# A change to a kernel

A Trainium2 kernel in Tile. Each change is traced through the code before it is run; then its result is given, and at the end why.

## The inputs

From the reference program:

~~~python
D_MODEL = 1024
BATCH = 1
SEQ = 256
DEPTH = 1
CTX_LEN = 256
GRID_W = 64
EPS = 1e-6
ATT_HEADS = 8
ATT_KV_HEADS = 2
ATT_GROUP = ATT_HEADS // ATT_KV_HEADS
HEAD_DIM = 128
ROPE_PAIRS_PER_AXIS = HEAD_DIM // 4
ROPE_THETA = 10000.0
Q_BLOCK = 128
GLA_HEADS = 4
GLA_DK = 64
GLA_DV = 128
GLA_RANK = 16
GLA_TAU = 16.0
GLA_CHUNK = 64
HY_WIDTH = 512
HY_ORDER = 2
HY_BANDS = 16
HY_EMB = 1 + 2 * HY_BANDS
HY_FFN = 64
HY_DECAY_SLOW = -math.log(1e-2) / 1.5
HY_DECAY_FAST = -math.log(1e-2) / 0.3
N_EXPERTS = 16
N_GROUPS = 4
EXPERTS_PER_GROUP = N_EXPERTS // N_GROUPS
TOP_K = 2
D_EXPERT = 512
N_BRANCH = 3
ATT_Q_W = ATT_HEADS * HEAD_DIM
ATT_KV_W = ATT_KV_HEADS * HEAD_DIM
GLA_K_W = GLA_HEADS * GLA_DK
GLA_V_W = GLA_HEADS * GLA_DV
KV_SPLITS = (ATT_KV_W, ATT_KV_W, GLA_K_W, GLA_V_W, 2 * GLA_RANK)
REST_SPLITS = (ATT_Q_W, GLA_K_W, GLA_V_W, 3 * HY_WIDTH, N_BRANCH * D_MODEL)
N_KV_COLS = sum(KV_SPLITS)
N_IN = N_KV_COLS + sum(REST_SPLITS)
DEPTH_2 = 2
PLE_DIM = 256
def setup_inputs(seed=0):
    out = dict(first_inputs(seed))
    for name, value in second_inputs(seed + 1).items():
        if name != "x":
            out[name + "_2"] = value
    return out
def setup_inputs(seed=0):
    import zlib
    import numpy as np
    out = dict(_drawn_inputs(seed))
    spreads = {}
    factors = {'q_norm_g': 8.0,
     'k_norm_g': 8.0,
     'gla_ba': 8.0,
     'gla_norm_g': 5.134,
     'hy_conv_b': 4.454,
     'hy_pos_b1': 8.0,
     'hy_sin_freq': 8.0,
     'hy_pos_b2': 5.719,
     'hy_decay': 2.85,
     'ab_q_norm_2': 8.0,
     'ab_kv_norm_2': 8.0,
     'c_subln_2': 8.0,
     'ffn_conv_b_2': 8.0}
    for name, (base, spread) in spreads.items():
        noise = np.random.default_rng([zlib.crc32(name.encode()), seed]).standard_normal(out[name].shape)
        drawn = base * np.exp(spread * noise) if base else spread * noise
        out[name] = jnp.asarray(drawn.astype(out[name].dtype))
    for name, factor in factors.items():
        out[name] = (out[name] * factor).astype(out[name].dtype)
    return out
~~~

## The kernel

This version passes the check below. Parts that the changes do not touch are left out, as marked.

~~~python
import math
from contextlib import ExitStack
import numpy as np
import concourse.bass as bass
import concourse.tile as tile
from concourse import mybir
F32 = mybir.dt.float32
F32R = mybir.dt.float32r
I32 = mybir.dt.int32
AF = mybir.ActivationFunctionType
OP = mybir.AluOpType
AX = mybir.AxisListType.X
PSUM = bass.MemoryType.PSUM
N = 256
D = 1024
CAP = 64
N_EXP = 16
ALPHA = 4 ** 0.25
LAMBDA_INIT = 0.8 - 0.6 * math.exp(-0.3)
FF = 2816
CGROUPS = {
    "base": "ident ones pick up ones16 slots prio invf_a invf_b",
    "gla": "incl_f incl_b suf_f suf_b low ind",
    "rope": "cos2 sin2",
    "fwd": "fwd",
    "zt": "zt ntn",
    "inv": "inv",
    "win": "lnc",
}
def shape_constants():
    f32 = np.float32
    s = np.arange(128)[:, None]
    t = np.arange(128)[None, :]
    same = (s // 64) == (t // 64)
    sixteenth = f32(1 / 16)
    one = {}
    one["ident"] = np.eye(128)
    one["incl_f"] = (s <= t) & same
    one["incl_b"] = (s >= t) & same
    one["suf_f"] = (s > t) & same
    one["suf_b"] = (s < t) & same
    one["low"] = s > t
    one["up"] = s < t
    one["ones"] = np.ones((128, 128))
    one["pick"] = np.tile(s % 32 == 0, (1, 128))
    one["ind"] = (np.arange(128)[:, None] // 64) == np.arange(2)[None, :]
# ... lines 47 to 53 stand in the diff
    inv = (f32(10000.0) ** (-np.arange(32, dtype=f32) / f32(32))).astype(f32)
    ang = np.concatenate([(tok // 64).astype(f32)[:, None] * inv, (tok % 64).astype(f32)[:, None] * inv], 1)
    cos, sin = np.cos(ang), np.sin(ang)
    c2 = np.concatenate([cos, cos], 1).reshape(2, 128, 128)
    s2 = np.concatenate([-sin, sin], 1).reshape(2, 128, 128)
    one["cos2"] = c2.transpose(1, 0, 2).reshape(128, 256)
    one["sin2"] = s2.transpose(1, 0, 2).reshape(128, 256)
# ... lines 61 to 65 left out
    one["fwd"] = fwd.transpose(1, 0, 2).reshape(128, 1024)
# ... lines 67 to 71 left out
    one["inv"] = inv_t.transpose(1, 0, 2).reshape(128, 1024)
    tf = np.arange(256, dtype=f32)
# ... lines 74 to 78 left out
    one["zt"] = zt
    for nm, rot in (("invf_a", 16), ("invf_b", 32)):
        e = np.arange(0, rot, 2, dtype=f32) / f32(rot)
        one[nm] = np.tile((f32(1) / (f32(500000.0) ** e).astype(f32)).astype(f32)[None, :], (128, 1))
# ... lines 83 to 87 left out
    one["lnc"] = lnc.transpose(1, 0, 2).reshape(128, 512)
    cols, groups, at, n = {}, {}, [], 0
    for g, names in CGROUPS.items():
        start = n
        for k in names.split():
            v = np.asarray(one[k], dtype=f32)
            cols[k] = (g, slice(n - start, n - start + v.shape[1]))
            at.append(v)
# ... lines 96 to 106 left out
def lay_out(I):
# ... lines 108 to 112 left out
    eo = np.concatenate([np.arange(0, 128, 2), np.arange(1, 128, 2)])
# ... lines 114 to 127 left out
    wg, wu, wd = (I["moe_w_" + k][0] for k in ("gate", "up", "down"))
    out["moe_gu"] = np.concatenate([pack(np.concatenate([wg[e], wu[e]], 1), 2, 1024) for e in range(N_EXP)], 0)
    out["moe_down"] = np.concatenate([pack(wd[e], 2, 1024) for e in range(N_EXP)], 0)
# ... lines 131 to 159 left out
    out["par"] = np.ascontiguousarray(np.concatenate([par[k] for k, _ in PAR], 1))
# ... lines 161 to 166 left out
    og = np.concatenate([np.arange(1, 128, 2), np.arange(0, 128, 2)])
# ... lines 168 to 191 left out
def stream_order():
    o = []
    def add(name, lo, hi, kt, cols, cut="k"):
        for i in range(lo, hi):
            o.append((name, i, kt, cols, cut))
# ... lines 197 to 203 left out
    for b in range(3):
# ... lines 205 to 210 left out
                add("w_gog", 0, 2, 4, 512)
        if b == 0:
            add("w_hyu", 0, 6, 8, 256, "c")
            add("w_br_att", 0, 4, 8, 256, "c")
        else:
            for j in range(2):
                add("w_br_gla" if b == 1 else "w_br_hy", j, j + 1, 4, 512, "c")
# ... lines 218 to 228 stand in the diff
    add("ab_kv", 0, 1, 2, 1024)
    add("ab_out", 0, 4, 2, 1024, "c")
    for i in range(2):
        if i:
            for n in range(4):
                add("c_qk", 2 * n, 2 * n + 2, 4, 512)
                add("c_v", n, n + 1, 8, 256)
            add("c_out", 0, 4, 2, 1024, "c")
        add(f"ple_proj{i}", 0, 1, 2, 1024)
        for j in range(11):
            add(f"ffn_gate{i}", j, j + 1, 8, 256, "c")
            add(f"ffn_up{i}", j, j + 1, 8, 256, "c")
            if j in range(1, 9):
                add(f"ffn_down{i}", j - 1, j, 2, 1024)
        add(f"ffn_down{i}", 8, 11, 2, 1024)
        add(f"ple_gate{i}", 0, 4, 4, 512)
    return o
BUFS = {"u8": 19, "u4": 8, "u2": 6, "u1": 3, "uh": 4, "us": 7}
RAW = {None: 3, "mod1": 8, "moe_gu": 9, "moe_down": 9}
RAW_MOE = 15
PIECES = {"k": 2, "c": 2, "3": 3, "": 1}
AHEAD = {None: 3}
NEAR = 4
class Clocked:
    now = {"P": 0.0, "S": 0.0, "V": 0.0}
    there, last, table = {}, 0.0, None
    def __init__(self, engine, kind):
        self.engine, self.kind = engine, kind
    def __getattr__(self, name):
# ... lines 258 to 260 left out
        def call(*args, **kw):
# ... lines 262 to 267 left out
            else:
# ... lines 269 to 271 left out
                if k == "S" and args[2] not in (Clocked.table, AF.Copy, AF.Identity, AF.Square, AF.Abs):
# ... lines 273 to 285 left out
class Side:
    def __init__(self):
        self.jobs = []
    def add(self, gen):
        self.jobs.append([gen, max(Clocked.now["S"], Clocked.now["V"]) + 0.15])
        return gen
    def step(self):
# ... lines 293 to 295 left out
        if wait is self:
            self.jobs.pop(0)
# ... lines 298 to 301 left out
    def tick(self):
        if self.jobs and Clocked.now["P"] >= self.jobs[0][1]:
            self.step()
    def finish(self, g):
        while any(j[0] is g for j in self.jobs):
            self.step()
def program(ctx, tc, A, out, dump=None):
# ... lines 309 to 311 left out
    sb = ctx.enter_context(tc.tile_pool(name="sb", bufs=1))
    pp = ctx.enter_context(tc.tile_pool(name="pp", bufs=8, space=PSUM))
    V, S, G, P = nc.vector, nc.scalar, nc.gpsimd, nc.tensor
    V, S, P = Clocked(V, "V"), Clocked(S, "S"), Clocked(P, "P")
    Clocked.now.update(P=0.0, S=0.0, V=0.0)
    Clocked.there.clear()
    uid = [0]
    def T(shape, name, dt=F32, tag=None):
        n = 4
        for s in shape[1:]:
            n *= s
        if tag is None:
            for t, lim in (("us", 128), ("uh", 512), ("u1", 1024), ("u2", 2048), ("u4", 4096), ("u8", 8192)):
                if n <= lim:
                    tag = t
                    break
        uid[0] += 1
        t = sb.tile(list(shape), dt, tag=tag, bufs=BUFS.get(tag, 1), name=f"{name}{uid[0]}")
        return t
    def T2(shape, name):
        n = 4 * math.prod(shape[1:])
        if n > 4096:
            return T(shape, name + "H", F32R), T(shape, name + "L", F32R)
        t = T([shape[0], 2, *shape[1:]], name, F32R)
        return t[:, 0], t[:, 1]
    def PS(name="ps"):
        uid[0] += 1
        t = pp.tile([128, 512], F32, tag="ps", bufs=8, name=f"{name}{uid[0]}")
        return t
    def mm3(ps, aH, aL, bH, bL, start, stop):
        P.matmul(ps, aH, bH, start=start, stop=False)
        P.matmul(ps, aH, bL, start=False, stop=False)
        P.matmul(ps, aL, bH, start=False, stop=stop)
    def split(h, l, src):
        S.activation(h, src, AF.Copy)
        V.tensor_tensor(l, src, h, op=OP.subtract)
    def bcast(ap, cols):
        return bass.AP(tensor=ap.tensor, offset=ap.offset, ap=[[0, 128], [1, cols]])
    def rsqrt(v, n, tag="us"):
# ... lines 351 to 353 left out
        for _ in range(3):
# ... lines 355 to 358 left out
    def rsqrt1(v, eps):
        w, y, a = (T([128, 1], "rs") for _ in range(3))
        V.tensor_scalar(w, v, eps, -0.5, op0=OP.add, op1=OP.mult)
        V.tensor_scalar(y.bitcast(I32), w.bitcast(I32), -0.5, 519526879.0, op0=OP.mult, op1=OP.add)
        for _ in range(3):
# ... lines 364 to 367 left out
    pieces = [(i, u) for i, o in enumerate(order) for u in range(PIECES.get(o[4], 1))]
    raws, halves = {}, {}
    pos = {"raw": 0, "split": 0, "take": 0}
    def load(depth=None):
        at = order[pieces[min(pos["take"], len(pieces) - 1)][0]][0]
        while pos["raw"] < len(order):
            i = pos["raw"]
            name, b, kt, cols, _ = order[i]
            if len(raws) >= (depth or (RAW_MOE if at[:3] == name[:3] == "moe" else RAW.get(at, RAW[None]))):
                break
            t = T([128, kt, cols], "raw", tag="u8")
# ... lines 379 to 381 left out
    def stream(depth=0):
        load()
        here = pieces[min(pos["take"], len(pieces) - 1)][0]
        depth = depth or AHEAD.get(order[here][0], AHEAD[None])
        while pos["split"] < len(pieces) and len(halves) <= depth:
            i, u = pieces[pos["split"]]
# ... lines 388 to 390 left out
            if cut is not None:
# ... lines 392 to 399 left out
                halves[i, u] = T2(list(w.shape), "w")
                split(*halves[i, u], w)
                if u == n - 1:
                    raws.pop(i)
                    load()
            pos["split"] += 1
    def take(name, b, u=0):
        i, v = pieces[pos["take"]]
        assert order[i][:2] == (name, b) and u == v, (order[i], v, name, b, u)
        stream()
        pos["take"] += 1
        return halves.pop((i, u)) if order[i][4] is not None else raws.pop(i)
    side = Side()
    def lin_tok(name, first, nk, xs, mts, cols, evac, sub=None, cut=2, hold=0, ready=None):
        ps = {m: PS() for m in mts}
        at, n, kept = 0, nk * cut, []
        def go(m, w, at, last):
# ... lines 417 to 423 left out
            side.tick()
        for i in range(n):
            w = take(name, first + i // cut, i % cut)
# ... lines 427 to 430 left out
            if i < hold:
                kept.append((w, at))
# ... lines 433 to 440 left out
    def lin_two(name, xs, evac, ready):
        ps = {(n, m): PS() for n in range(2) for m in range(2)}
        for part in ((0, 1, 2, 3, 4, 5), (6, 7)):
            kept = []
            for m in range(2):
                for j, i in enumerate(part):
                    n, u = divmod(i, 4)
                    if m == 0:
                        kept.append(take(name, 2 * n + u // 2, u % 2))
# ... lines 450 to 463 left out
    def feat_block(name, b, x, per=1):
        for u in range(2):
            wh, wl = take(name, b, u)
            for j in range(per):
# ... lines 468 to 471 left out
                side.tick()
                if g % 2:
                    yield ps
    cg = {}
    def load_consts(g, eng):
        sp = CSPAN[g]
        t = T([128, sp.stop - sp.start], "c_" + g, tag="c_base" if g == "base" else None)
        eng.dma_start(t, A["cdata"][:, sp])
        cg[g] = t
    def C(name):
        g, sl = CCOLS[name]
        return cg[g][:, sl]
    par = T([128, NPAR], "par", tag="par")
    S.dma_start(par, A["par"])
    load_consts("base", S)
    load_consts("zt", S)
    xc = []
    for name in ("x", "ctx"):
        t = T([128, 2, D], name)
        nc.sync.dma_start(t, A[name].rearrange("(m p) d -> p m d", p=128))
        xc.append(t)
    load_consts("fwd", S)
# ... lines 494 to 502 left out
    ident = C("ident")
# ... lines 504 to 513 left out
        V.tensor_scalar(k, k, magic, None, op0=OP.subtract)
# ... lines 515 to 519 left out
    def hy_filters():
# ... lines 521 to 533 left out
        hid = None
        for i, w in enumerate((w1, w2)):
# ... lines 536 to 542 left out
            hid = T([64, 256], "hid")
# ... lines 544 to 574 left out
        ps = PS()
# ... lines 576 to 604 left out
        for w, src, base in ((0, E_, 0), (1, O_, 256)):
# ... lines 606 to 625 left out
    for i, src in enumerate(xc):
# ... lines 627 to 632 left out
    for i, src in enumerate(xc):
# ... lines 634 to 637 left out
    for src in xc:
# ... lines 639 to 694 left out
    def attention():
# ... lines 696 to 719 left out
        for m in range(2):
            src = aq[:, m].rearrange("p (h d) -> p h d", h=8)
# ... lines 722 to 740 left out
        for m in range(4):
            src = kv[:, m, :256].rearrange("p (h d) -> p h d", h=2)
# ... lines 743 to 779 left out
        def turn(h):
            pt = pts[h] = T([128, 4, 2, 128], "pT")
            for m in range(2):
                ps = PS()
                e, _ = probs.pop((h, m))
# ... lines 785 to 827 left out
    ps = PS()
# ... lines 829 to 832 left out
    def gla():
        load_consts("gla", S)
        gain = T([128, 128], "gain", tag="uh")
        S.dma_start(gain, bcast(A["gla_g"], 128))
        wa = T([33, 512], "wa", tag="u2")
# ... lines 838 to 843 left out
        yield 6.0
        las = T([128, 2, 2, 512], "la")
        for i in (2, 3, 0, 1):
# ... lines 847 to 853 left out
            if i == 3:
                yield
        la, cla = las[:, 0], las[:, 1]
        yield
        kw = T([128, 2, 512], "kw")
        for i in range(2):
            ps = PS()
            P.matmul(ps[:, :256], C("low"), cla[:, i, :256], start=True, stop=i == 1)
            if i == 0:
                P.matmul(ps[:, :256], C("ones16"), cla[:, 1, :256], start=False, stop=True)
            P.matmul(ps[:, 256:], C("up"), cla[:, i, 256:], start=True, stop=i == 0)
            if i == 1:
                P.matmul(ps[:, 256:], C("ones16"), cla[:, 0, 256:], start=False, stop=True)
# ... lines 867 to 869 left out
        ps = PS()
        for i in range(2):
            for dp in range(4):
                c = (i * 4 + dp) * 2
                P.matmul(ps[:, c:c + 2], la[:, i, dp * 128:dp * 128 + 128], C("ind"), start=True, stop=True)
        dec = T([128, 2, 4, 2], "gdec")
        S.activation(dec.rearrange("p i d c -> p (i d c)"), ps[:, :16], AF.Exp)
        yield
        states = {}
        for d in range(2):
# ... lines 880 to 886 left out
            S.activation(Sf.rearrange("p a c -> p (a c)"), ps, AF.Copy)
        attb = T([128, 2, 4, 128], "att")
        V.memset(attb, 0.0)
        yield
# ... lines 891 to 895 left out
        def direction(d):
            w = "fb"[d]
            for i in ((0, 1), (1, 0))[d]:
                cols = slice(d * 256, d * 256 + 256)
                ps = PS()
                P.matmul(ps[:, :256], C("incl_" + w), la[:, i, cols], start=True, stop=True)
                P.matmul(ps[:, 256:], C("suf_" + w), la[:, i, cols], start=True, stop=True)
# ... lines 903 to 911 left out
                yield
                ps = PS()
                for z in range(2):
                    for p in range(2):
                        P.transpose(ps[:, (2 * z + p) * 128:(2 * z + p) * 128 + 128], qk[:, z, p * 128:p * 128 + 128], ident)
                qkT = T([128, 2, 2, 128], "qkT")
                S.activation(qkT.rearrange("p z a t -> p (z a t)"), ps, AF.Copy)
# ... lines 919 to 928 left out
                yield
# ... lines 930 to 937 left out
                for n, r in enumerate(order):
# ... lines 939 to 945 left out
                    yield
# ... lines 947 to 956 left out
        while both:
            both = [g for g in both if next(g, g) is not g]
            yield
        while "gog" not in st:
            yield
# ... lines 962 to 965 left out
        yH, yL = T2([128, 4, 256], "yg")
        st["ygla"] = (yH, yL)
        ys = []
        for h in range(2):
# ... lines 970 to 980 left out
            ys.append(y)
        yield
        for h2 in range(2):
            ps = PS()
            for a in range(2):
                for i in range(2):
                    P.transpose(ps[:, a * 256 + i * 128:a * 256 + i * 128 + 128], ys[a][:, 2 * i + h2], ident)
            split(yH[:, 2 * h2:2 * h2 + 2], yL[:, 2 * h2:2 * h2 + 2], ps.rearrange("p (a t) -> p a t", a=2))
        dump("yglaH", yH)
        dump("yglaL", yL)
    glj = gla()
    def gate_cols():
        gog = T([128, 2, 512], "gog")
        lin_tok("w_gog", 0, 2, xs_of(hs[0]), range(2), 512, lambda m, ps: S.activation(gog[:, m], ps, AF.Copy))
        st["gog"] = gog
    def hyena_cols():
# ... lines 997 to 999 left out
        for b in range(6):
# ... lines 1001 to 1008 left out
            side.tick()
        st["uc"] = uc
    def hyena():
        while "uc" not in st:
            yield
        load_consts("fwd", S)
        load_consts("inv", S)
        yield 6.0
        fH, fL = T2([128, 2, 512], "fwd")
        split(fH, fL, C("fwd").rearrange("p (m f) -> p m f", m=2))
        invH, invL = T2([128, 4, 256], "inv")
        split(invH, invL, C("inv").rearrange("p (k t) -> p k t", k=4))
        zH, zL = T2([128, 2, 512], "z")
        x1 = T([128, 2, 512], "x1t")
        for m in range(2):
            ps = PS()
            for c in range(4):
                P.transpose(ps[:, c * 128:c * 128 + 128], st["uc"][2][:, c, m * 128:m * 128 + 128], ident)
            split(zH[:, m], zL[:, m], ps)
            ps = PS()
            for c in range(4):
                P.transpose(ps[:, c * 128:c * 128 + 128], st["uc"][0][:, c, m * 128:m * 128 + 128], ident)
            S.activation(x1[:, m], ps, AF.Copy)
        yield
        for o in range(2):
            YH, YL = T2([128, 4, 512], "Y")
            sp = st["spec"][o]
            sC, sD = sp[:, 0], sp[:, 1]
            for ft in range(2):
# ... lines 1038 to 1052 left out
                split(YH[:, ft], YL[:, ft], a)
                split(YH[:, 2 + ft], YL[:, 2 + ft], c)
                yield
            if o == 0:
                zH, zL = T2([128, 2, 512], "z")
                for m in range(2):
# ... lines 1059 to 1064 left out
                    split(zH[:, m], zL[:, m], z)
                yield
            else:
                yH, yL = T2([128, 4, 256], "yh")
                st["yhy"] = (yH, yL)
                for c2 in range(2):
# ... lines 1071 to 1074 left out
                            mm3(ps[:, a * 256:a * 256 + 256], YH[:, k, c], YL[:, k, c], invH[:, k], invL[:, k], k == 0, k == 3)
                    y = T([128, 2, 256], "yt")
                    V.tensor_tensor(y, ps.rearrange("p (a t) -> p a t", a=2), st["uc"][1][:, 2 * c2:2 * c2 + 2], op=OP.mult)
                    split(yH[:, 2 * c2:2 * c2 + 2], yL[:, 2 * c2:2 * c2 + 2], y)
        dump("yhyH", yH)
        dump("yhyL", yL)
    side.finish(hyf)
    hyj = hyena()
    glj = side.add(glj)
    hyj = side.add(hyj)
    acc2, mod2 = {}, []
    def mod_block(i):
        mod_spread()
        hf, k = divmod(i, 8)
        w = take("mod2", i)
        if k == 0:
            acc2[hf] = PS("mod")
        mod_rows(w, k, acc2[hf])
        if k == 4:
            st["bm"] = bm = T([128, 512], "bm")
# ... lines 1095 to 1097 left out
        if k == 7:
            bm = st["bm"]
            V.tensor_tensor(bm, acc2.pop(hf), bm, op=OP.add)
    def mod_spread():
        if "bm" in st and not acc2:
            r = st.pop("bm")
            ps = [PS() for _ in range(4)]
            for j in range(4):
                P.matmul(ps[j], C("pick")[32 * j:32 * j + 32], r[32 * j:32 * j + 32], start=True, stop=True)
            for q in range(2):
                t = T([128, D], "mod2")
                for n in range(2):
                    S.activation(t[:, n * 512:n * 512 + 512], ps[2 * q + n], AF.Copy)
                mod2.append(t)
    msum = mH = mL = None
    n_mod = 0
    for b, br in ((2, "att"), (1, "gla"), (0, "hy")):
        g = T([128, 8, 256], "gate")
        for j in range(4):
            ps, = feat_block("w_brg", 4 * b + j, by_k(hs[0]))
            S.activation(g[:, 2 * j:2 * j + 2], ps.rearrange("p (a t) -> p a t", a=2), AF.Copy)
# ... lines 1119 to 1121 left out
            side.tick()
# ... lines 1123 to 1127 left out
        side.finish({"att": att, "gla": glj, "hy": hyj}[br])
        y = st["y" + br]
        ys = y.__getitem__ if br == "att" else by_k(y)
        if br == "hy":
            mH, mL = T2([128, 8, 256], "m")
        per = 2 if br == "att" else 4
        for i in range(8 // per):
            for j, ps in enumerate(feat_block("w_br_" + br, i, ys, per // 2)):
# ... lines 1136 to 1140 left out
                if br == "hy":
                    split(mH[:, c], mL[:, c], msum[:, c])
            side.tick()
            if br != "att":
                for _ in range(2):
# ... lines 1146 to 1150 left out
    def lin_sq(name, xs, evac, before=()):
        ps = {(m, n): PS() for m in range(2) for n in range(2)}
        kept = []
        def go(m, n, q, w):
# ... lines 1155 to 1157 left out
            side.tick()
        for q in range(4):
            if q in before:
                before[q]()
            if q == 2 and "prepare" in st:
                st.pop("prepare")()
            for n in range(2):
                w = (n, q, take(name, q, n))
                go(0, *w)
                if q > 0:
                    kept.append(w)
# ... lines 1169 to 1183 left out
        V.scalar_tensor_tensor(mod2[2], mod2[2], 1.0, g2n, op0=OP.add, op1=OP.mult)
# ... lines 1185 to 1187 left out
    h2H, h2L = T2([128, 2, D], "h2")
    h2T = T([128, 8, 256], "h2T")
    h2s = {}
    def ev_out(m, ps):
        gate1, shift2, scale2, _ = mod2
# ... lines 1193 to 1203 left out
        V.tensor_tensor(h, h, shift2, op=OP.add)
        h2s[m] = h
    lin_sq("w_out", xs_of((mH, mL)), ev_out, {1: spread})
    gate2 = mod2[3]
# ... lines 1208 to 1211 left out
    for m in range(2):
        c = slice(m * 128, m * 128 + 128)
        for k4 in range(2):
            ps = PS()
            for k in range(4):
                P.transpose(ps[:, k * 128:k * 128 + 128], h2s[m][:, (4 * k4 + k) * 128:(4 * k4 + k) * 128 + 128], ident)
            S.activation(h2T[:, 4 * k4:4 * k4 + 4, c], ps.rearrange("p (k t) -> p k t", k=4), AF.Copy)
        for k in range(8):
            P.matmul(psr[:, m * 16:m * 16 + 16], h2T[:, k, c], rw[:, k], start=m + k == 0, stop=m == 1 and k == 7)
    E3 = [128, 2, N_EXP]
    def R(shape, name):
        return T(shape, name, tag="us")
    sc = R(E3, "scores")
    S.activation(sc.rearrange("p m e -> p (m e)"), psr[:, :32], AF.Tanh, scale=0.5)
    for m in range(2):
        S.activation(h2H[:, m], h2s[m], AF.Copy)
    V.tensor_scalar(sc, sc, 0.5, 0.5, op0=OP.mult, op1=OP.add)
# ... lines 1229 to 1236 left out
    V.tensor_reduce(gs, pr, axis=AX, op=OP.max)
    def first_max(v, n, prio):
        shape = [128, 2, n]
        mx = R([128, 2], "fm")
        V.tensor_reduce(mx, v, axis=AX, op=OP.max)
        p = R(shape, "fp")
        V.tensor_tensor(p, v, mx.unsqueeze(2).to_broadcast(shape), op=OP.is_equal)
        V.tensor_tensor(p, p, prio.unsqueeze(1).to_broadcast(shape), op=OP.mult)
        V.tensor_reduce(mx, p, axis=AX, op=OP.max)
        V.tensor_tensor(p, p, mx.unsqueeze(2).to_broadcast(shape), op=OP.is_equal)
        return p
    big = 3.0e38
    grp = first_max(gs.rearrange("p (m g) -> p m g", g=4), 4, C("prio")[:, 12:16])
    ing = R(E3, "ing")
    V.tensor_copy(ing.rearrange("p m (g e) -> p (m g) e", e=4), grp.rearrange("p m g -> p (m g)").unsqueeze(2).to_broadcast([128, 8, 4]))
    V.tensor_tensor(sel, sel, ing, op=OP.mult)
    V.tensor_scalar(ing, ing, big, -big, op0=OP.mult, op1=OP.add)
    V.tensor_tensor(sel, sel, ing, op=OP.add)
    oh1 = first_max(sel, N_EXP, C("prio"))
    V.scalar_tensor_tensor(sel, oh1, -big, sel, op0=OP.mult, op1=OP.add)
    oh2 = first_max(sel, N_EXP, C("prio"))
    mask, gates = R(E3, "mask"), R(E3, "gates")
    V.tensor_tensor(mask, oh1, oh2, op=OP.add)
    V.tensor_tensor(gates, mask, sc, op=OP.mult)
    den = R([128, 2], "den")
    V.tensor_reduce(den, gates, axis=AX, op=OP.add)
    V.reciprocal(den, den)
    V.tensor_tensor(gates, gates, den.unsqueeze(2).to_broadcast(E3), op=OP.mult)
    dump("gates", gates)
    ps = PS()
    P.matmul(ps[:, 0:16], C("up"), mask[:, 0], start=True, stop=True)
    P.matmul(ps[:, 16:32], C("up"), mask[:, 1], start=True, stop=False)
    P.matmul(ps[:, 16:32], C("ones16"), mask[:, 0], start=False, stop=True)
    P.matmul(ps[:, 32:48], C("ones"), mask[:, 0], start=True, stop=False)
    P.matmul(ps[:, 32:48], C("ones"), mask[:, 1], start=False, stop=True)
    rank = R(E3, "rank")
    V.tensor_copy(rank.rearrange("p m e -> p (m e)"), ps[:, :32])
    most = R([128, 1], "most")
    V.tensor_reduce(most, ps[:, 32:48], axis=AX, op=OP.max)
    most_i = T([128, 1], "mosti", I32, tag="us")
# ... lines 1277 to 1280 left out
    with tc.If(full > CAP):
        fw = [T([128, 1024], "full") for _ in range(3)]
        gu = {(q, m): PS("full") for q in range(2) for m in range(2)}
        fps = [PS("full") for _ in range(2)]
        hfs, hts = ([T([128, 512], "full") for _ in range(2)] for _ in range(2))
        turn = [0]
        for e in range(N_EXP):
# ... lines 1288 to 1297 left out
            for m in range(2):
# ... lines 1299 to 1301 left out
                V.tensor_scalar(hf, hf, gates[:, m, e:e + 1], None, op0=OP.mult)
                for k in range(4):
                    P.transpose(ps[:, k * 128:k * 128 + 128], hf[:, k * 128:k * 128 + 128], ident)
                S.activation(ht, ps, AF.Copy)
            for k in range(4):
                w = fetch("down", 4 * e + k)
# ... lines 1308 to 1310 left out
            for m in range(2):
                for n in range(2):
                    o = x1[:, m, n * 512:n * 512 + 512]
                    V.tensor_tensor(hfs[m], gu[n, m], gate2[:, n * 512:n * 512 + 512], op=OP.mult)
                    V.tensor_tensor(o, o, hfs[m], op=OP.add)
    keep = R([128, 1], "keep")
    V.tensor_scalar(keep, most, float(CAP), None, op0=OP.is_le)
    V.tensor_scalar(gates, gates, keep, None, op0=OP.mult)
    pa = [[PS("pa") for _ in range(2)] for _ in range(2)]
# ... lines 1320 to 1335 stand in the diff
            ps = PS()
            for k in range(4):
# ... lines 1338 to 1361 stand in the diff
    for w, n in (("a", 8), ("b", 16)):
        ang = T([128, 2, n], "ang", tag="us")
        for m in range(2):
            V.tensor_scalar(ang[:, m], C("invf_" + w), posf[:, m:m + 1], None, op0=OP.mult)
        af = ang.rearrange("p m n -> p (m n)")
        k = T([128, 2 * n], "rk", tag="us")
        magic = 12582912.0
        V.tensor_scalar(k, af, 1 / (2 * math.pi), magic, op0=OP.mult, op1=OP.add)
        V.tensor_scalar(k, k, magic, None, op0=OP.subtract)
# ... lines 1371 to 1373 left out
        c2, s2 = T([128, 2, 2, n], "c2", tag="uh"), T([128, 2, 2, n], "s2", tag="uh")
# ... lines 1375 to 1382 left out
    pr = T([128, 2, 64], "lamp", tag="u1")
    lp = lp.rearrange("p (a b d) -> p a b d", a=2, b=2)
    V.tensor_tensor(pr, lp[:, :, 0], lp[:, :, 1], op=OP.mult)
    l2 = T([128, 2], "lam2")
    V.tensor_reduce(l2, pr, axis=AX, op=OP.add)
    S.activation(l2, l2, AF.Exp)
    V.scalar_tensor_tensor(lam, l2[:, 1:2], -LAMBDA_INIT, l2[:, 0:1], op0=OP.add, op1=OP.subtract)
    V.tensor_scalar(sg, Pc("subln"), 1.0 - LAMBDA_INIT, None, op0=OP.mult)
    gated, hids, done = {}, {}, {}
    low, high = slice(0, 64), slice(64, 128)
# ... lines 1393 to 1399 stand in the diff
            t = T([128, 512], "gu")
            S.activation(t, ps, AF.Copy)
            gated[e] = t
    def hidden(e):
        t = gated.pop(e)
        ps = PS()
        for f in range(4):
            P.transpose(ps[:, f * 128:f * 128 + 128], t[:, f * 128:f * 128 + 128], ident)
        p4 = ps.rearrange("p (f w s) -> p f w s", f=4, w=2)
        hid = T([128, 4, 64], "hid")
# ... lines 1410 to 1457 stand in the diff
            c = slice(n * 512, n * 512 + 512)
            if n:
                V.tensor_copy(x[:, m, c], pa[m][n])
            else:
                S.activation(x[:, m, c], pa[m][n], AF.Copy)
    def feat_tile(hl, src, m, nk):
        c = slice(m * 128, m * 128 + 128)
        for k4 in range(0, nk, 4):
            w = min(4, nk - k4)
            ps = PS()
            for a in range(w):
                P.transpose(ps[:, a * 128:a * 128 + 128], src[:, m, (k4 + a) * 128:(k4 + a) * 128 + 128], ident)
            v = ps[:, :w * 128].rearrange("p (a t) -> p a t", a=w)
            split(hl[0][:, k4:k4 + w, c], hl[1][:, k4:k4 + w, c], v)
    def to_feat(src, nk):
        hl = T2([128, nk, 256], "x")
        for m in range(2):
            feat_tile(hl, src, m, nk)
        return hl
    def rope2(v, w, m, nh):
        c2, s2 = rot[w]
        n = c2.shape[3]
        t = T([128, nh, 2, n], "rp", tag="u1")
# ... lines 1481 to 1484 left out
        V.tensor_tensor(v4, v4, t, op=OP.add)
    def soft(ps, scale, e, nb, sm, add=None):
# ... lines 1487 to 1490 left out
        V.tensor_reduce(nb, p2, axis=AX, op=OP.max)
# ... lines 1492 to 1494 left out
    def diagonal(r):
        n = r.shape[1]
        d = T([128, n, 128], "diag", tag="u1")
        V.reciprocal(r, r)
        for m in range(n):
            V.tensor_scalar(d[:, m], ident, r[:, m:m + 1], None, op0=OP.mult)
# ... lines 1501 to 1509 left out
    def turn_head(e, d=None):
        t = T([128, 2, 256], "pp", tag="u4")
        ps = PS()
        for m in range(2):
            for k in range(2):
                o, i = ps[:, (k * 2 + m) * 128:(k * 2 + m) * 128 + 128], e[:, m, k * 128:k * 128 + 128]
                if d is None:
                    P.transpose(o, i, ident)
                else:
                    P.matmul(o, i, d[:, m], start=True, stop=True)
        S.activation(t, ps.rearrange("p (k t) -> p k t", k=2), AF.Copy)
        return t
    def pair_attention(get, scale, add, v, y, base):
        probs, pts = {}, {}
        yH, yL = y
        def weigh(p):
# ... lines 1526 to 1530 left out
            split(yH[:, base + p], yL[:, base + p], ps[:, :256])
        for p in range(6):
            if 0 < p < 5:
                for a in range(2):
                    pts[2 * p - 2 + a] = turn_head(*probs.pop(2 * p - 2 + a))
# ... lines 1536 to 1539 left out
            if p < 4:
                new = []
                for ps in banks:
                    e, s = T([128, 2, 256], "pe"), T([128, 2, 2], "sm")
                    soft(ps, scale, e, s[:, 0], s[:, 1], add)
                    new.append((e, s[:, 1]))
                yield
                for a, (e, sm) in enumerate(new):
                    probs[2 * p + a] = e, diagonal(sm)
            yield
    def load_p(i):
        pt = T([128, 2, 256], "pt")
        S.dma_start(pt, A[f"p{i}"].rearrange("(k p) t -> p k t", p=128))
        hl = T2([128, 2, 256], "p")
        split(*hl, pt)
        return hl
    def ple_proj(i, p):
        o = T([128, 2, D], "pq")
        ws = [take(f"ple_proj{i}", 0, k) for k in range(2)]
        for m in range(2):
            for n in range(2):
                ps = PS("pq")
                for k in range(2):
                    h, l = xs_of(p)(k, m)
                    c = slice(n * 512, n * 512 + 512)
                    mm3(ps, h, l, ws[k][0][:, 0, c], ws[k][1][:, 0, c], k == 0, k == 1)
                S.activation(o[:, m, n * 512:n * 512 + 512], ps, AF.Copy)
        return o
    def mixer_ab(x, evac):
        load_consts("win", S)
        p = load_p(0)
        lnc = C("lnc").rearrange("p (m t) -> p m t", m=2)
        xf = T2([128, 8, 256], "x")
# ... lines 1573 to 1577 left out
        for n in range(2):
            lin_tok("ab_c", 2 * n, 2, xs, range(2), 336, lambda m, ps: S.activation(lat[:, m, n * 336:n * 336 + 336], ps[:, :336], AF.Copy),
# ... lines 1580 to 1593 left out
        def ev_qk(n, m, ps):
            S.activation(qk[n][:, m], ps, AF.Copy)
            rope2(qk[n][:, m].rearrange("p (h d) -> p h d", h=8)[:, :, :16], "a", m, 8)
        va = T([128, 2, 512], "va")
        for n in range(3):
            lin_tok("ab_a", 2 * n, 2, xs, range(2), 512, (lambda m, ps: ev_qk(n, m, ps)) if n < 2 else lambda m, ps: S.activation(va[:, m], ps, AF.Copy))
# ... lines 1600 to 1605 left out
        y = T2([128, 8, 256], "ab")
# ... lines 1607 to 1609 left out
        ja = side.add(pair_attention(get_a, 0.125, lnc, va, y, 0))
        side.tick()
        qb = T([128, 2, 768], "qb")
        for n in range(2):
            lin_tok("ab_q", n, 1, xs_of(cq), range(2), 384, lambda m, ps: S.activation(qb[:, m, n * 384:n * 384 + 384], ps[:, :384], AF.Copy), cut=3)
        kb = T([128, 2, 8, 96], "kb")
        vb = T([128, 2, 8, 64], "vb")
        ps = {(m, n): PS() for m in range(2) for n in range(2)}
        for u in range(2):
            wh, wl = take("ab_kv", 0, u)
# ... lines 1620 to 1623 left out
        for m in range(2):
            for n in range(2):
                p3 = ps[m, n].rearrange("p (h d) -> p h d", h=4)
                S.activation(kb[:, m, 4 * n:4 * n + 4, :64], p3[:, :, :64], AF.Copy)
                S.activation(vb[:, m, 4 * n:4 * n + 4], p3[:, :, 64:], AF.Copy)
            V.tensor_copy(kb[:, m, :, 64:], lat[:, m, 640:].unsqueeze(1).to_broadcast([128, 8, 32]))
            rope2(qb[:, m].rearrange("p (h d) -> p h d", h=8)[:, :, 64:], "b", m, 8)
        side.tick()
        bT = []
        for t in (qb.rearrange("p m (h d) -> p m h d", h=8), kb):
            h_, l_ = T2([96, 8, 256], "bT")
            for h in range(0, 8, 2):
                ps = PS()
                for a in range(2):
                    for m in range(2):
                        P.transpose(ps[:96, a * 256 + m * 128:a * 256 + m * 128 + 128], t[:, m, h + a], ident)
                split(h_[:, h:h + 2], l_[:, h:h + 2], ps[:96].rearrange("p (a t) -> p a t", a=2))
                if h % 4:
                    side.tick()
            bT += [h_, l_]
        jb = side.add(pair_attention(lambda h: [t[:, h] for t in bT], 96 ** -0.5, None, vb.rearrange("p m h d -> p m (h d)"), y, 4))
        side.tick()
        side.finish(ja)
        st["p"] = p
        lin_sq("ab_out", xs_of(y), evac, {2: lambda: side.finish(jb)})
        dump("abH", y[0])
    def mixer_c(x, evac):
        xf = T2([128, 8, 256], "x")
        xs = xs_of(xf)
        yH, yL = T2([128, 8, 256], "yc")
        def attention(n, qk, vc):
# ... lines 1655 to 1659 left out
            es = [T([128, 2, 2, 256], "pe") for _ in range(2)]
            for j, ps in enumerate(banks):
                a, h = j % 2, j // 2
                soft(ps, 0.125, es[h][:, a], nb[:, a, h], sm[:, a, h])
            yield
            V.reciprocal(sm[:, 1], sm[:, 1])
            V.scalar_tensor_tensor(sm[:, 1], sm[:, 1], lam, sm[:, 0], op0=OP.mult, op1=OP.mult)
            for h, e in enumerate(es):
# ... lines 1668 to 1671 left out
            yield
            pts = [turn_head(e[:, 0]) for e in es]
            yield
            ps = PS("oc")
            for h, pt in enumerate(pts):
# ... lines 1677 to 1681 left out
            S.activation(o.rearrange("p h d -> p (h d)"), ps, AF.Copy)
# ... lines 1683 to 1689 left out
            yield
            ps = PS()
            for h in range(2):
                for m in range(2):
                    P.transpose(ps[:, h * 256 + m * 128:h * 256 + m * 128 + 128], o[:, 2 * m + h], ident)
            k, p2 = slice(2 * n, 2 * n + 2), ps.rearrange("p (a t) -> p a t", a=2)
            S.activation(yH[:, k], p2, AF.Copy, scale=sg)
            V.scalar_tensor_tensor(yL[:, k], p2, sg, yH[:, k], op0=OP.mult, op1=OP.subtract)
# ... lines 1698 to 1700 left out
        for n in range(4):
            qk, vc = T([128, 2, 512], "qk"), T([128, 2, 256], "vc")
            lin_tok("c_qk", 2 * n, 2, xs, range(2), 512, lambda m, ps: S.activation(qk[:, m], ps, AF.Copy),
# ... lines 1704 to 1743 left out
    def ffn(i, xf, evac):
# ... lines 1745 to 1747 left out
        hid, ws = {}, {}
        def down(j, m, k):
            hH, hL = hid[j]
            if (j, k) not in ws:
                ws[j, k] = take(f"ffn_down{i}", j, k)
            wh, wl = ws[j, k]
            c = slice(m * 128, m * 128 + 128)
            for n in range(2):
                v = slice(n * 512, n * 512 + 512)
                mm3(pd[m][n], hH[:, k, c], hL[:, k, c], wh[:, 0, v], wl[:, 0, v], j == 0 and k == 0, j == 10 and k == 1)
            if m:
                ws.pop((j, k))
# ... lines 1760 to 1817 left out
~~~

## The check

Each version is built for the chip and then run in the instruction-level simulator with its race detector on. The run must end, and the outputs must be finite and agree with the reference within bounds. A version can fail by a data race, a semaphore race, a deadlock, NaN or inf, wrong values, a read of memory that it has not written, or a refusal by the build. The simulator fills memory that was never written with NaN and refuses most reads of bytes that still belong to an earlier tile. Tile gives a tile its slot at its first write; tiles of one tag take their slots in the order in which the code first writes them, while other ready work may be reordered; a deadlock over slots is found when the kernel is built.

## Change 1, to the kernel above

~~~diff
--- before.py
+++ after.py
@@ -47,7 +47,7 @@
     for k in ("incl_f", "incl_b", "suf_f", "suf_b", "low", "up", "ind"):
         one[k] = one[k] * sixteenth
     one["ones16"] = np.ones((128, 128)) / 16
-    one["slots"] = np.tile(np.arange(64)[None, :] / 16, (128, 2))
+    one["slots"] = np.tile(np.arange(64)[None, :] / 16, (128, 1))
     one["prio"] = np.tile((16 - np.arange(16))[None, :], (128, 1))
     tok = np.arange(256)
     one["ntn"] = np.stack([-(tok[:128] / f32(256)), -(tok[128:] / f32(256))], 1)
@@ -218,11 +218,12 @@
                 add("mod2", m2, m2 + 2, 1, 2048, None)
                 m2 += 2
     add("w_out", 0, 4, 2, 1024, "c")
-    for e in range(N_EXP + 1):
-        if e < N_EXP:
-            add("moe_gu", 4 * e, 4 * e + 4, 2, 1024, None)
-        if e:
-            add("moe_down", 2 * e - 2, 2 * e, 2, 1024, None)
+    for e in range(N_EXP):
+        add("moe_gu", 4 * e, 4 * e + 4, 2, 1024, None)
+        if e > 1 and e % 2 == 0 or e == N_EXP - 1:
+            g = (e - 1) // 2
+            for i in (0, 2, 1, 3):
+                add("moe_down", 4 * g + i, 4 * g + i + 1, 2, 1024, None)
     add("ab_c", 0, 4, 4, 336)
     add("ab_a", 0, 6, 4, 512)
     add("ab_q", 0, 2, 3, 384, "3")
@@ -1320,16 +1321,13 @@
     for m in range(2):
         for n in range(2):
             P.matmul(pa[m][n], ident, x1[:, m, n * 512:n * 512 + 512], start=True, stop=False)
-    g2 = T([128, 512], "g2")
-    for n in range(2):
-        S.activation(g2[n * 64:n * 64 + 64], gate2[n * 64:n * 64 + 64, n * 512:n * 512 + 512], AF.Copy)
     grouped = {}
-    def gather(e):
-        dp = T([128, 2, 2, 2, 64], "dp", F32R)
+    def gather(g):
+        dp = T([128, 2, 2, 64], "dp", F32R)
         for m in range(2):
             for a in range(2):
-                V.tensor_scalar(dp[:, m, a].rearrange("p d s -> p (d s)"), C("slots"), rank[:, m, e + a:e + a + 1],
-                                mask[:, m, e + a:e + a + 1], op0=OP.is_equal, op1=OP.mult)
+                e = 2 * g + a
+                V.tensor_scalar(dp[:, m, a], C("slots"), rank[:, m, e:e + 1], mask[:, m, e:e + 1], op0=OP.is_equal, op1=OP.mult)
         yield
         xg = T([128, 8, 2, 64], "xg")
         for kq in range(2):
@@ -1338,24 +1336,21 @@
                 c = slice((kq * 4 + k) * 128, (kq * 4 + k) * 128 + 128)
                 for m in range(2):
                     for w, src in enumerate((h2H, h2L)):
-                        P.matmul(ps[:, k * 128:k * 128 + 128], src[:, m, c], dp[:, m, :, 0], start=m + w == 0, stop=m + w == 2)
+                        P.matmul(ps[:, k * 128:k * 128 + 128], src[:, m, c], dp[:, m], start=m + w == 0, stop=m + w == 2)
             V.tensor_copy(xg[:, kq * 4:kq * 4 + 4], ps.rearrange("p (k a s) -> p k a s", k=4, a=2))
             yield
         ps = PS()
+        for m in range(2):
+            d = dp[:, m].rearrange("p a s -> p (a s)").bitcast(F32)
+            P.transpose(ps[:, m * 128:m * 128 + 128], d, ident)
         for a in range(2):
             for m in range(2):
-                P.transpose(ps[:, a * 256 + m * 128:a * 256 + m * 128 + 128], dp[:, m, a].rearrange("p d s -> p (d s)").bitcast(F32), ident)
-        back = T([128, 2, 256], "back", F32R)
-        S.activation(back, ps.rearrange("p (a t) -> p a t", a=2), AF.Copy)
-        yield
-        ps = PS()
-        for a in range(2):
-            for m in range(2):
-                P.matmul(ps[:, a:a + 1], dp[:, m, a].rearrange("p d s -> p (d s)").bitcast(F32), gates[:, m, e + a:e + a + 1], start=m == 0, stop=m == 1)
-        gsl = T([128, 2], "gsl")
-        V.tensor_copy(gsl, ps[:, :2])
-        for a in range(2):
-            grouped[e + a] = (xg[:, :, a], back[:, a], gsl[:, a:a + 1])
+                d = dp[:, m].rearrange("p a s -> p (a s)").bitcast(F32)
+                P.matmul(ps[a * 64:a * 64 + 64, 256:257], d[:, a * 64:a * 64 + 64], gates[:, m, 2 * g + a:2 * g + a + 1], start=m == 0, stop=m == 1)
+        back, gsl = T([128, 256], "back", F32R), T([128, 1], "gsl")
+        S.activation(back, ps[:, :256], AF.Copy)
+        V.tensor_copy(gsl, ps[:, 256:257])
+        grouped[g] = (xg, back, gsl)
     posf = T([128, 2], "posf")
     V.tensor_copy(posf, posi)
     rot = {}
@@ -1393,7 +1388,7 @@
     def gate_up(e, i, ps):
         w = take("moe_gu", 4 * e + i)
         for k in range(2):
-            x = grouped[e][0][:, 2 * i + k]
+            x = grouped[e // 2][0][:, 2 * i + k, e % 2]
             for a, q in enumerate((low, high)):
                 P.matmul(ps[q], x, w[:, k, a * 512:a * 512 + 512], start=i + k == 0, stop=i + k == 4)
         if i == 3:
@@ -1410,48 +1405,49 @@
         S.activation(hid, p4[:, :, 0], AF.Silu)
         V.tensor_tensor(hid, hid, p4[:, :, 1], op=OP.mult)
         hids[e] = hid
-    def down(e):
-        hid = hids.pop(e)
-        _, back, gsl = grouped.pop(e)
+    def down(g):
+        _, back, gsl = grouped.pop(g)
+        ps = [PS(), PS()]
+        for i in range(2):
+            ws = [take("moe_down", 4 * g + 2 * a + i) for a in range(2)]
+            for k in range(2):
+                for n in range(2):
+                    for a, q in enumerate((low, high)):
+                        P.matmul(ps[n][q], hids[2 * g + a][:, 2 * i + k], ws[a][:, k, n * 512:n * 512 + 512], start=i + k == 0, stop=i + k == 2)
+        done[g] = back, []
+        for n in range(2):
+            hl = T2([128, 512], "y")
+            y = T([128, 512], "y")
+            V.scalar_tensor_tensor(y, ps[n], gsl, gate2[:, n * 512:n * 512 + 512], op0=OP.mult, op1=OP.mult)
+            split(*hl, y)
+            done[g][1].append(hl)
+    def combine(g):
+        back, ys = done.pop(g)
+        for n in range(2):
+            for m in range(2):
+                for w in range(2):
+                    P.matmul(pa[m][n], back[:, m * 128:m * 128 + 128], ys[n][w], start=False, stop=g == N_EXP // 2 - 1 and w == 1)
+    side.finish(side.add(gather(0)))
+    for e in range(N_EXP):
+        g = e // 2
+        if e % 2 == 0 and e + 2 < N_EXP:
+            nxt = side.add(gather(g + 1))
         ps = PS()
-        for i in range(2):
-            w = take("moe_down", 2 * e + i)
-            for k in range(2):
-                for a, q in enumerate((low, high)):
-                    P.matmul(ps[q], hid[:, 2 * i + k], w[:, k, a * 512:a * 512 + 512], start=i + k == 0, stop=i + k == 2)
-        yH, yL = T2([128, 512], "y")
-        y = T([128, 512], "y")
-        V.scalar_tensor_tensor(y, ps, gsl, g2, op0=OP.mult, op1=OP.mult)
-        split(yH, yL, y)
-        done[e] = (yH, yL, back)
-    def combine(e):
-        yH, yL, back = done.pop(e)
-        for m in range(2):
-            for w, y in enumerate((yH, yL)):
-                for n, q in enumerate((low, high)):
-                    P.matmul(pa[m][n], back[q, m * 128:m * 128 + 128], y[q], start=False, stop=e == N_EXP - 1 and w == 1)
-    side.finish(side.add(gather(0)))
-    for e in range(N_EXP + 1):
-        if e < N_EXP:
-            if e % 2 == 0 and e + 2 < N_EXP:
-                nxt = side.add(gather(e + 2))
-            ps = PS()
-            for i in range(4):
-                gate_up(e, i, ps)
-                if i == 0 and e > 1:
-                    combine(e - 2)
-                if i == 1 and e:
-                    hidden(e - 1)
-                if i > 1:
-                    side.tick()
-            if e % 2 and e + 1 < N_EXP:
-                side.finish(nxt)
-        else:
-            combine(e - 2)
-            hidden(e - 1)
-        if e:
-            down(e - 1)
-    combine(N_EXP - 1)
+        for i in range(4):
+            gate_up(e, i, ps)
+            if i == 1 and e:
+                hidden(e - 1)
+            if i == 2 and e % 2 and g:
+                combine(g - 1)
+            if i != 1:
+                side.tick()
+        if e % 2 and e + 1 < N_EXP:
+            side.finish(nxt)
+        if e % 2 == 0 and g:
+            down(g - 1)
+    hidden(N_EXP - 1)
+    down(N_EXP // 2 - 1)
+    combine(N_EXP // 2 - 1)
     x = T([128, 2, D], "x2")
     def sum_x(m):
         for n in range(2):
~~~

### Trace

1. The hunks in order.
- `slots`: the constant shrinks from [128,128] to [128,64]; `c_base` loses 64 columns.
- `stream_order`: `moe_down` blocks now come four at a time, in order (0,2,1,3) per expert pair g.
- `g2` is removed; `gather(g)` takes a pair index; `dp` becomes [128,2,2,64] F32R (1024 B, tag u1, was 2048 B, u2).
- Gather tail: one PSUM tile holds two transposes (columns 0:256) and four gate matmuls (column 256); `back` [128,256] F32R (u1, was u2); `gsl` [128,1].
- `gate_up` reads `grouped[e // 2][0][:, 2*i+k, e % 2]`.
- `down(g)` uses two PSUM tiles and `hids[...]` without pop; `combine(g)` contracts over 128 partitions; the expert loop is reordered.

2. Stream order against `take`. `add` gives: gu0, gu1, gu2, down(g=0) since (2-1)//2=0, gu3, gu4, down(1), ..., gu14, down(6), gu15, down(7) since e=15 is `N_EXP - 1`. The loop calls `down(g - 1)` after even e with g>0: e=2 gives down(0), e=14 gives down(6), and down(7) follows the loop. Inside `down`, i=0 takes 4g, 4g+2 and i=1 takes 4g+1, 4g+3, which is (0,2,1,3). Expert 2g+a block i was `2*e + i` = 4g+2a+i, the same index. The assert in `take` holds. The overflow branch reads `fetch("down", ...)`, whose lines are left out and unchanged.

3. `dp` and `xg`. Each `dp[:, m, a]` is 64 wide and `C("slots")` is now 64 wide. All four (m,a) parts are written before the matmuls. `dp[:, m]` is [128,2,64], 128 columns in (a s) order, which is what `dp[:, m, :, 0]` supplied; `xg` keeps its layout (k a s). `xg[:, 2*i+k, e % 2]` is [128,64], the old `xg[:, :, a][:, 2*i+k]`.

4. The gather bank. Transposes: `d` is [128 tokens, 128 (a s)], output partitions (a s), columns m*128 to m*128+128. So `back[(a s), m*128+token]`. Gate matmuls: stationary `d[:, a*64:a*64+64]`, output partitions a*64 to a*64+64, column 256, moving [128,1] fp32; the old code used the same bitcast operand and one column. Does a `start=True` spoil the transposes? The Trainium skill, "PSUM — Partial Sum Buffer", states that it clears bits, not data, over the bank for the quadrants written. a=0: m=0 starts on quadrants 0-1, m=1 adds. a=1 does the same on quadrants 2-3, after a=0 is complete. Columns 0:256 keep their data. `S.activation` and `V.tensor_copy` then read one bank from two engines, which that page warns collides if concurrent; both read one tile, and Tile serializes same-bank pairs of two engines within a tile. Column 256 is written on all 128 partitions, so `gsl` reads nothing unwritten.

5. `down(g)` values. `hids[e]` is [128,4,64]; slice `2*i+k` is the stationary, output `ps[n][q]` with q by expert a. Start at i=k=0 for each (n,a), four groups in distinct bank and quadrant pairs; stop at i=k=1. All writes use 128 contraction rows, so they are column tiles, not row tiles. `ps[n]` partition (a s) matches `gsl`. `gate2[:, n*512:...]` is read on all partitions; `mod_spread` builds it by `C("pick")` matmuls with a full 128-partition output, a row repeated on every partition. `scalar_tensor_tensor` has one PSUM input and SBUF operands starting at partition 0. Availability: down(0) runs after e=2; hidden(0) ran in e=1, hidden(1) in e=2 at i=1. down(7) needs hids 14 (e=15) and 15 (after the loop). `grouped.pop(g-1)` follows the last `gate_up` use at e=2g-1.

6. `combine`. At e=3, i=2: combine(0), after down(0). At e=15: combine(6). After the loop: combine(7), with stop on w==1 for each `pa[m][n]`. Stationary `back[:, m*128:...]` is [(a s), token], moving `ys[n][w]` is [(a s), 512], both F32R. Empty slots have zero rows in `back` and finite y. Each pair is added once to all four accumulators.

7. PSUM slots. `pa` holds 4 of 8. Does the rest deadlock? During e: the gate_up `ps`, one `hidden` bank, one gather bank at a time, each evacuated before the next yield. `down` takes two, after `gated[e]` was copied. Written in code order, each new bank needs only a release by instructions written earlier, with at most gate_up plus one more open. Four banks suffice.

8. Tag u1 has `"u1": 3` and gains two tenants. `T` sizes: `dp` 4*2*2*64 = 1024 B, `back` 4*256 = 1024 B, `hid` 4*4*64 = 1024 B; the limit test `n <= 1024` puts all three in u1. Before, only `hid` was there, released by `down(e)` one expert later. First writes follow code order:
- gather(0), finished: dp0 written, last read by the gate matmuls; back0 written, live until combine(0) at e=3.
- `pr` ("lamp", u1) is short-lived and printed before the loop.
- e=0 and e=1: gather(1) writes dp1; hidden(0) at e=1, i=1 writes hid0, live until down(0) after e=2. `side.finish(nxt)` at the end of e=1 forces back1 by then.

9. Order matters for back1. If hid0 is written before back1: back0, dp1, hid0 hold three slots. back1 needs dp1 released; dp1's last readers are the transposes and gate matmuls into PSUM, which do not need back1, so dp1 is released and back1 takes the slot. If back1 comes first, hid0 takes dp1's slot. Either way the end of e=1 leaves back0, hid0, back1 live: all three slots.

10. e=2. The next u1 write is dp2 (a tick after `side.add(gather(2))`) or hid1 (`hidden(1)` at i=1). Which live tile can be released?
- hid0: its readers are down(0)'s matmuls, groups with a=0. Those read only hid0 and weights, four over (i,k) per n. If the scheduler runs them early, ahead of the a=1 matmuls, hid0 is released and one slot opens.
- If hid1 is next in order it takes that slot, down(0) completes, hid1 frees, combine(0) frees back0, and dp2 proceeds. If dp2 is first, it takes the slot, is consumed by gather matmuls, then hid1 follows.
So with free reordering a cycle is not certain from u1 alone.

11. Does that early run exist? `ps[n][low]` and `ps[n][high]` are writes to the same tile and bank, in code order n, a interleaved: (k=0,n=0,a=0), (k=0,n=0,a=1), ... then (k=1,n=0,a=0) into the same `ps[0]` after the a=1 write that needs hid1. Tile gives two TensorE writes to one bank queue order, so hid0's later readers stand behind a matmul reading hid1. hid0 is then released only after hid1 is written. back0 needs combine(0), which needs y from all of down(0), hence hid1. back1 needs down(1), hence hid2 and hid3, later in tag order. hid1 has no slot: back0, hid0, back1 all depend on it. The tick policy in `Side.step` is partly left out, but step 9 holds for either order.

12. Remaining tags. u4 takes two `T2` y tiles per pair, beside other tenants, against 8; u2 loses tenants; us has 7 for `gsl`, `lam` and the routing tiles still live (gates, mask, rank), with gsl freed at down. None closes a cycle earlier.

13. Weighing. Indices, shapes and accumulation groups close cleanly. The u1 tag needs four live tiles (back0, back1, hid0, hid1) at e=2 with three slots, and each release depends on hid1. The one open point is whether the half-partition writes to `ps[n]` are kept in order; if they are, the build should find a slot deadlock before any run. The forecast is a deadlock.

Verdict before the run: it deadlocks (chance of passing: 14 in 100).

### Result

The version deadlocked.

~~~text
DeadlockException: Deadlock detected!
Tile dp718_5820 (needed by I-5821, InstTensorScalarPtr from kernel.py::285) is waiting for a slot of tag 'u1' of pool 'sb' (bufs=3); all of that tag's slots are held by back694_5696, back708_5781, hid712_5796.
Tile raw732_5904 (needed by I-5905, InstDMACopy from kernel.py::380) is waiting for a slot of tag 'u8' of pool 'sb' (bufs=19); all of that tag's slots are held by h2H594_3909, h2L595_3910, raw632_4107, raw633_4109, raw634_4111, raw635_4113, raw698_5710, raw699_5716, raw702_5741, raw706_5768, raw710_5785, raw713_5799, raw714_5805, raw717_5814, raw719_5825, raw722_5839, raw725_5864, raw730_5892, raw731_5894.
If the tiles on a line above must be live at the same time, raise bufs= for their tag or give some of them another tag.
  line 1811, in kernel: build(nc, arrays)
  line 1804, in build: with tile.TileContext(nc) as tc, ExitStack() as ctx:
~~~

## Trying a fix

Steps 8 to 11 found it: back694, back708 and hid712 fill the three u1 slots, and dp718 is next in order, ahead of hid1. The u8 line is likely the resulting stall of weight tiles. back can live outside u1; u2 lost g2, dp and the old back.

~~~diff
--- before.py
+++ after.py
@@ -1348,5 +1348,5 @@
                 d = dp[:, m].rearrange("p a s -> p (a s)").bitcast(F32)
                 P.matmul(ps[a * 64:a * 64 + 64, 256:257], d[:, a * 64:a * 64 + 64], gates[:, m, 2 * g + a:2 * g + a + 1], start=m == 0, stop=m == 1)
-        back, gsl = T([128, 256], "back", F32R), T([128, 1], "gsl")
+        back, gsl = T([128, 256], "back", F32R, tag="u2"), T([128, 1], "gsl")
         S.activation(back, ps[:, :256], AF.Copy)
         V.tensor_copy(gsl, ps[:, 256:257])
~~~

With back in u2, u1 needs at most two hid tiles and one dp, which fits three slots. u2 holds up to three back tiles, one gu and one y, five of six, and its slot size stays 2048 B, so space does not grow. In u8, 15 raw tiles, one taken weight and the two h2 tiles make 18 of 19. The risk is a left-out tenant of u2, or a value fault that the deadlock hid. Chance of passing: 86 in 100.

The patched version passed the check.

The run confirms that moving `back` to `u2` removes the slot cycle: the version builds and its outputs pass, though it was not run on a chip. The `u8` stall went with it, with `u8` untouched. The patch cures the fault and adds no explicit dependency, though `back` now shares the slots of `u2` with `gu` and `y`; each 1024 B `back` occupies a 2048 B slot. The forecast's "one y" is what must fit at a time: `down` writes two, and both can be live.

## Why change 1 failed

The fault is a slot cycle in one tag, made by the size rule of `T`: a tile given no tag goes to `u1` when it takes 513 to 1024 bytes per partition. Before the change `dp` and `back` took 2048 B and went to `u2`, and each expert's `down(e)` read one `hid`, so that `hid` could be freed without the next one. After it both take 1024 B and join `hid` in `u1`, and `down(g)` reads two `hid` tiles, the second of which stands behind `dp` in the queue for a slot.

On a chip. The build stops while the instructions are being ordered, so no program exists and nothing reaches a chip.

The trace in hindsight. Steps 8, 10 and 11 decided it. Step 11's "hid1 has no slot" names the second waiter; the message shows the `dp` of `gather(2)` first in line, a case that step 10 allowed. Step 13's "needs four live tiles" counts the holders and hid1; with dp2 written first, five are wanted until dp2 frees. The failing run shows that hid0 was not released early, but not whether bank order alone prevented it. Step 9 left the order open, with lines of `Side.step` left out; the ids suggest that back1 preceded hid0. Step 12 counted nothing for `u8`, which the message also shows full; the patched version passed with that tag unchanged, so its line was a consequence. Step 12's remark that `u2` loses tenants held, and gave `back` its place.

To carry over. When a change resizes tiles whose pool tag is chosen by byte size, recompute each tag and list that tag's first writes in code order against `bufs`. Check especially where a consumer now needs two tiles of the tag at once, while tiles holding the other slots wait on that consumer.
